# A change to a kernel

A Trainium2 kernel in Tile. Each change is traced through the code before it is run; then its result is given, and at the end why.

## The inputs

From the reference program:

~~~python
D_MODEL = 2048
BATCH = 1
SEQ = 256
DEPTH = 2
CHUNK = 64
EXPAND = 2
D_INNER = EXPAND * D_MODEL
HEAD_DIM = 128
N_HEADS = D_INNER // HEAD_DIM
N_LEFT_CHUNKS = 8
BAND = (N_LEFT_CHUNKS + 1) * CHUNK
REL_CLIP = 256
N_REL = 2 * REL_CLIP + 1
Q_BLOCK = 128
N_A_LAYERS = DEPTH // 2
N_B_LAYERS = DEPTH - N_A_LAYERS
EPS = 1e-6
NEG_INF = -1e30
kernel_name = "yoco_chunked_relbias_forgetting_attn"
_drawn_inputs = setup_inputs
def setup_inputs(seed: int = 0) -> dict:
    key = jax.random.key(seed)
    ks = jax.random.split(key, 16)
    f32 = jnp.float32
    d_scale = D_MODEL ** -0.5
    out_scale = 0.5 * D_INNER ** -0.5
    x = jax.random.normal(ks[0], (BATCH, SEQ, D_MODEL), f32)
    a_norm = 1.0 + 0.02 * jax.random.normal(ks[1], (N_A_LAYERS, D_MODEL), f32)
    a_w_in = d_scale * jax.random.normal(ks[2], (N_A_LAYERS, D_MODEL, 4 * D_INNER), f32)
    a_rel_bias = 0.1 * jax.random.normal(ks[3], (N_A_LAYERS, N_HEADS, N_REL), f32)
    a_w_out = out_scale * jax.random.normal(ks[4], (N_A_LAYERS, D_INNER, D_MODEL), f32)
    kv_norm = 1.0 + 0.02 * jax.random.normal(ks[5], (D_MODEL,), f32)
    kv_w = d_scale * jax.random.normal(ks[6], (D_MODEL, 2 * D_INNER), f32)
    f_w = d_scale * jax.random.normal(ks[7], (D_MODEL, N_HEADS), f32)
    f_b = jnp.linspace(1.0, 5.0, N_HEADS, dtype=f32) + 0.1 * jax.random.normal(ks[8], (N_HEADS,), f32)
    b_norm = 1.0 + 0.02 * jax.random.normal(ks[9], (N_B_LAYERS, D_MODEL), f32)
    b_w_in = d_scale * jax.random.normal(ks[10], (N_B_LAYERS, D_MODEL, 2 * D_INNER), f32)
    b_w_out = out_scale * jax.random.normal(ks[11], (N_B_LAYERS, D_INNER, D_MODEL), f32)
    final_norm = 1.0 + 0.02 * jax.random.normal(ks[12], (D_MODEL,), f32)
    return {"x": x, "a_norm": a_norm, "a_w_in": a_w_in, "a_rel_bias": a_rel_bias,
            "a_w_out": a_w_out, "kv_norm": kv_norm, "kv_w": kv_w, "f_w": f_w,
            "f_b": f_b, "b_norm": b_norm, "b_w_in": b_w_in, "b_w_out": b_w_out,
            "final_norm": final_norm}
def setup_inputs(seed=0):
    import zlib
    import numpy as np
    out = dict(_drawn_inputs(seed))
    spreads = {}
    factors = {'a_norm': 8.0,
     'a_rel_bias': 8.0,
     'kv_norm': 8.0,
     'f_w': 2.932,
     'b_norm': 8.0,
     'final_norm': 2.903}
    for name, (base, spread) in spreads.items():
        noise = np.random.default_rng([zlib.crc32(name.encode()), seed]).standard_normal(out[name].shape)
        drawn = base * np.exp(spread * noise) if base else spread * noise
        out[name] = __import__('jax').numpy.asarray(drawn.astype(out[name].dtype))
    for name, factor in factors.items():
        out[name] = (out[name] * factor).astype(out[name].dtype)
    return out
~~~

## The kernel

This version passes the check below.

~~~python
import numpy as np
from contextlib import ExitStack
import concourse.bass as bass
import concourse.tile as tile
from concourse import mybir
from concourse.masks import make_identity
from concourse._compat import with_exitstack
F32 = mybir.dt.float32
F32R = mybir.dt.float32r
AF = mybir.ActivationFunctionType
OP = mybir.AluOpType
AX = mybir.AxisListType
P = 128
S = 256
NT = S // P
D = 2048
DI = 4096
H = 32
DH = 128
CHUNK = 64
REL = 256
NREL = 2 * REL + 1
EPS = 1e-6
NEG = -1e30
SCALE = DH ** -0.5
KD = D // P
KI = DI // P
HG = 2
NG = H // HG
GC = HG * DH
UN = 512
KB = 2
SQ = 32
NQ = P // SQ
RAW = 3
SPLIT = 4
DEPTH = 3
LATE = 8
KEPT = 5
BIG = 8
TERMS = 8
QK_STEPS = {0: 1, 6: 1, 7: 2}
PV_STEPS = {0: 1, 6: 1, 7: 2}
B1_STEPS = {0: 1, 6: 1, 7: 2}
B2_STEPS = {0: 1, 6: 1, 7: 2}
XT_STEPS = {0: 1, 5: 1, 6: 1, 7: 1, 8: 1}
LAST_STEPS = {0: 1, 5: 1, 6: 1, 7: 1, 8: 1, 12: 1, 13: 1, 14: 1}
def r32(ap):
    return ap.bitcast(F32)
@with_exitstack
def trunk(ctx, tc, x, x_t, a_norm, a_w_in, a_rel, a_w_out, kv_norm, kv_w, f_w, f_b,
          b_norm, b_w_in, b_w_out, final_norm, out):
    nc = tc.nc
    pe, act, dve, pool, sp = nc.tensor, nc.scalar, nc.vector, nc.gpsimd, nc.sync
    const = ctx.enter_context(tc.tile_pool(name="const", bufs=1))
    big = ctx.enter_context(tc.tile_pool(name="big", bufs=16))
    stream = ctx.enter_context(tc.tile_pool(name="stream", bufs=3))
    att = ctx.enter_context(tc.tile_pool(name="att", bufs=1))
    small = ctx.enter_context(tc.tile_pool(name="small", bufs=2))
    ps_acc = ctx.enter_context(tc.tile_pool(name="ps_acc", bufs=4, space=bass.MemoryType.PSUM))
    ps_at = ctx.enter_context(tc.tile_pool(name="ps_at", bufs=4, space=bass.MemoryType.PSUM))
    dram = ctx.enter_context(tc.tile_pool(name="dram", bufs=1, space=bass.MemoryType.DRAM))
    def bank(name):
        return ps_at.tile([P, 512], F32, name=name, tag="at")
    def big_tile(shape, dt, name):
        return big.tile(shape, dt, name=name, tag="big")
    xf = x.rearrange("b (t p) d -> p (b t) d", p=P)
    of = out.rearrange("b (t p) d -> p (b t) d", p=P)
    ident = const.tile([P, P], F32, name="ident")
    make_identity(nc, ident)
    gain = const.tile([P, 3 * KD], F32, name="gain")
    warm = const.tile([P, 1], F32, name="warm")
    pool.memset(warm, 0.0)
    act.activation(warm, warm, AF.Exp)
    def load_gains(norms, k0, eng):
        n = len(norms) * KD
        grow = small.tile([2 * KD, P], F32, name=f"grow{k0}", tag="grow", bufs=1)
        for i, g in enumerate(norms):
            eng.dma_start(out=grow[i * KD:(i + 1) * KD, :], in_=g.rearrange("(k p) -> k p", p=P))
        ps = bank(f"gain_ps{k0}")
        pe.transpose(ps[:, :n], grow[:n], ident[:n, :n])
        return dve.tensor_copy(gain[:, k0:k0 + n], ps[:, :n])
    gain_a = load_gains([a_norm], 0, act)
    GA, GKV, GB = 0, KD, 2 * KD
    def rstd_of(ssq, name):
        v = small.tile([P, NT], F32, name=f"v_{name}", tag="rs_v")
        dve.tensor_scalar(v, ssq, 1.0 / D, EPS, op0=OP.mult, op1=OP.add)
        sd = small.tile([P, NT], F32, name=f"sd_{name}", tag="rs_sd")
        act.activation(sd, v, AF.Sqrt)
        y = small.tile([P, NT], F32, name=f"y_{name}", tag="rs_y")
        dve.reciprocal(y, sd)
        r = const.tile([P, NT], F32, name=f"rstd_{name}")
        e = small.tile([P, NT], F32, name=f"e_{name}", tag="rs_e")
        dve.tensor_mul(e, y, y)
        dve.tensor_mul(e, e, v)
        dve.tensor_scalar(e, e, -0.5, 1.5, op0=OP.mult, op1=OP.add)
        dve.tensor_mul(r, y, e)
        hr = const.tile([P, NT], F32, name=f"half_{name}")
        dve.tensor_scalar(hr, r, 0.5, None, op0=OP.mult)
        return r, hr
    class Stat:
        def __init__(self, name, n):
            self.hi = [big_tile([P, BIG, S], F32R, name=f"{name}h{i}") for i in range(n // BIG)]
            self.lo = [big_tile([P, BIG, S], F32R, name=f"{name}l{i}") for i in range(n // BIG)]
        def h(self, k):
            return self.hi[k // BIG][:, k % BIG, :]
        def l(self, k):
            return self.lo[k // BIG][:, k % BIG, :]
    def advance(side, n=1):
        if side is not None:
            for _ in range(n):
                next(side, None)
    def finish(side):
        advance(side, 99)
    made = []
    def split_x(dst, src_ps, k, g0, like=lambda v: v):
        hi, lo = like(dst.h(k)), like(dst.l(k))
        gk = gain[:, g0 + k:g0 + k + 1]
        made.append(act.activation(hi, src_ps, AF.Copy, scale=gk))
        dve.scalar_tensor_tensor(lo, src_ps, gk, r32(hi), op0=OP.mult, op1=OP.subtract)
    def x_to_T(src, k0, outs):
        banks = []
        for c in range(0, 4, 2):
            ps = bank(f"xT_{k0 + c}")
            for i in range(2):
                for t in range(NT):
                    pe.transpose(ps[:, i * S + t * P:i * S + (t + 1) * P],
                                 src[t][:, (c + i) * P:(c + i + 1) * P], ident)
            banks.append(ps)
        for c in range(4):
            for dst, g0 in outs:
                split_x(dst, banks[c // 2][:, c % 2 * S:(c % 2 + 1) * S], k0 + c, g0)
            yield
    done = []
    def mm3(acc, lhs, k, t, hi, lo, nk):
        ts = slice(t * P, (t + 1) * P)
        pe.matmul(acc[t], lhs.h(k)[:, ts], hi, start=k == 0, stop=False)
        pe.matmul(acc[t], lhs.h(k)[:, ts], lo, start=False, stop=False)
        done.append(pe.matmul(acc[t], lhs.l(k)[:, ts], hi, start=False, stop=k == nk - 1))
    class Feed:
        def __init__(self, specs):
            self.todo = ((spec, b) for spec in specs for b in range(spec["nk"] // KB))
            self.ready = []
            self.his, self.splits = [], []
        def load(self, spec, b):
            raw = stream.tile([P, KB, UN], F32, name=f"{spec['name']}_raw{b}", tag="raw", bufs=RAW)
            sp.dma_start(out=raw, in_=spec["w"][b])
            return raw
        def begin(self):
            spec, b = next(self.todo, (None, 0))
            return spec and (spec, b, self.load(spec, b))
        def prepare(self, begun=None):
            begun = begun or self.begin()
            if not begun:
                return
            spec, b, raw = begun
            nm, h = spec["name"], b - (spec["nk"] // KB - spec["late"])
            if 0 <= h < spec["kept"]:
                both = big_tile([P, 2, KB, UN], F32R, f"{nm}_keep{b}")
                hi, lo = both[:, 0], both[:, 1]
            else:
                hi = stream.tile([P, KB, UN], F32R, name=f"{nm}_hi{b}", tag="hi", bufs=SPLIT)
                lo = stream.tile([P, KB, UN], F32R, name=f"{nm}_lo{b}", tag="lo", bufs=SPLIT)
            self.his.append(act.activation(hi, raw, AF.Copy))
            self.splits.append(dve.tensor_sub(lo, raw, r32(hi)))
            self.ready.append((hi, lo))
        def fill(self):
            while len(self.ready) <= DEPTH:
                n = len(self.ready)
                self.prepare()
                if len(self.ready) == n:
                    break
        def get(self):
            self.fill()
            return self.ready.pop(0)
    def spec(name, w, nk, late=0, kept=0):
        return dict(name=name, w=w, nk=nk, late=late, kept=kept)
    specs = []
    for g in range(NG):
        specs.append(spec(f"aqk{g}", a_w_in[2 * g], KD))
        specs.append(spec(f"avg{g}", a_w_in[2 * g + 1], KD))
    for u in range(4):
        specs.append(spec(f"ao{u}", a_w_out[u], KI))
    for g in range(NG):
        specs.append(spec(f"bkv{g}", kv_w[g], KD))
        specs.append(spec(f"bqg{g}", b_w_in[g], KD))
    for u in range(4):
        last = u == 3
        specs.append(spec(f"bo{u}", b_w_out[u], KI, LATE if last else 0, KEPT if last else 0))
    feed = Feed(specs)
    order = iter(specs)
    def unit(lhs):
        sp_ = next(order)
        nk, nb = sp_["nk"], sp_["nk"] // KB
        acc = [ps_acc.tile([P, UN], F32, name=f"{sp_['name']}_acc{t}", tag="acc") for t in range(NT)]
        held = []
        for b in range(nb):
            hi, lo = feed.get()
            hold = b >= nb - sp_["late"]
            if hold:
                held.append((b, hi, lo))
            for j in range(KB):
                for t in range(1 if hold else NT):
                    mm3(acc, lhs, b * KB + j, t, hi[:, j], lo[:, j], nk)
            yield acc
        for b, hi, lo in held:
            for j in range(KB):
                mm3(acc, lhs, b * KB + j, 1, hi[:, j], lo[:, j], nk)
    def turn(src, n, name):
        y = att.tile([P, NQ, n, SQ], F32, name=f"{name}Y", tag="Y")
        dve.transpose(y, src.rearrange("p n (j u) -> p j n u", u=SQ))
        z = att.tile([P, NQ, n, SQ], F32, name=f"{name}Z", tag="Z")
        for i in range(NQ):
            for j in range(NQ):
                pool.dma_start(out=z[j * SQ:(j + 1) * SQ, i], in_=y[i * SQ:(i + 1) * SQ, j])
        return z
    def evac_scaled(acc, c0, c1, rs, dst):
        for t in range(NT):
            act.activation(dst[:, t], acc[t][:, c0:c1], AF.Copy, scale=rs[:, t:t + 1])
    def split(srcs, tag):
        n, nt = len(srcs), srcs[0].shape[1]
        hi = att.tile([P, n, nt * P], F32R, name=f"{tag}h", tag=f"{tag}h")
        lo = att.tile([P, n, nt * P], F32R, name=f"{tag}l", tag=f"{tag}l")
        for k, src in enumerate(srcs):
            h, l = (v[:, k].rearrange("p (t i u) -> p t i u", t=nt, u=SQ) for v in (hi, lo))
            act.activation(h, src, AF.Copy)
            dve.tensor_sub(l, src, r32(h))
        return hi, lo
    def dot3(out_, a, b, stop=True):
        pe.matmul(out_, a[0], b[0], start=True, stop=False)
        pe.matmul(out_, a[0], b[1], start=False, stop=False)
        pe.matmul(out_, a[1], b[0], start=False, stop=stop)
    def attention(g, bias1, bias0, qk, vg, half, ocat):
        z = turn(qk.rearrange("p t (c d) -> p (t c) d", d=DH), NT * 2 * HG, "qk")
        qkT = z.rearrange("p i (t c) u -> p c t i u", t=NT)
        yield
        kh, kl = split([qkT[:, HG + i] for i in range(HG)], "wide")
        qh, ql = split([qkT[:, i, 1:] for i in range(HG)], "q1")
        q0 = att.tile([P, HG, P], F32, name="q0", tag="oT")
        act.activation(q0.rearrange("p h (i u) -> p h i u", u=SQ),
                       qkT[:, :HG, 0], AF.Copy)
        yield
        s1p = bank("s1p")[:, :].rearrange("p (i s) -> p i s", i=HG)
        s0p = bank("s0p")[:, :HG * P].rearrange("p (i s) -> p i s", i=HG)
        for i in range(HG):
            dot3(s1p[:, i], (qh[:, i], ql[:, i]), (kh[:, i], kl[:, i]))
        for i in range(HG):
            pe.matmul(s0p[:, i], q0[:, i], qkT[:, HG + i, 0], start=True, stop=True)
        NB = 1 + NT
        sg = att.tile([P, HG * NB + NT * HG, P], F32, name="sg", tag="R")
        sv = sg[:, :HG * NB].rearrange("p (i c) k -> p i (c k)", i=HG)
        nm = small.tile([P, NT, HG], F32, name="nm")
        sm = small.tile([P, NT, HG], F32, name="sm")
        for t, sp_, s_, bias in ((1, s1p, sv[:, :, P:], bias1), (0, s0p, sv[:, :, :P], bias0)):
            dve.scalar_tensor_tensor(s_, sp_, SCALE, bias, op0=OP.mult, op1=OP.add)
            dve.tensor_reduce(nm[:, t], s_, axis=AX.X, op=OP.max, negate=True)
            for i in range(HG):
                act.activation(s_[:, i], s_[:, i], AF.Exp, bias=nm[:, t, i:i + 1],
                               accum_out=sm[:, t, i:i + 1])
            if t:
                yield
        yield
        c = small.tile([P, NT, HG], F32, name="csc")
        dve.reciprocal(c, sm)
        dve.tensor_mul(c, c, half[:, :, None].to_broadcast([P, NT, HG]))
        (vh, vl, v1), gs = vg()
        for t in range(NT):
            for i in range(HG):
                act.activation(sg[:, HG * NB + t * HG + i], gs[:, t, i * DH:(i + 1) * DH], AF.Copy,
                               scale=c[:, t, i:i + 1])
        z = turn(sg, HG * NB + NT * HG, "sg")
        pT = z[:, :, :HG * NB].rearrange("p i (h c) u -> p h c i u", h=HG)
        gT = z[:, :, HG * NB:].rearrange("p i (t h) u -> p h t i u", t=NT)
        yield
        ph, pl = split([pT[:, i, :NT] for i in range(HG)], "wide")
        yield
        op = bank("op").rearrange("p (i s) -> p i s", i=HG)
        for i in range(HG):
            cols = slice(i * DH, (i + 1) * DH)
            dot3(op[:, i], (vh[:, cols], vl[:, cols]), (ph[:, i], pl[:, i]), False)
            pe.matmul(op[:, i, P:], v1[:, cols], pT[:, i, NT], start=False, stop=True)
        yield
        oT = att.tile([P, HG, S], F32, name="oT", tag="oT")
        for i in range(HG):
            dve.tensor_mul(*(v[:, i].rearrange("p (t i u) -> p t i u", t=NT, u=SQ) for v in (oT, op)), gT[:, i])
        h0 = g * HG
        hi = ocat.hi[h0 // BIG][:, h0 % BIG:h0 % BIG + HG, :]
        lo = ocat.lo[h0 // BIG][:, h0 % BIG:h0 % BIG + HG, :]
        act.activation(hi, oT, AF.Copy)
        dve.tensor_sub(lo, oT, r32(hi))
        yield
    def v_split(acc, c0, rs):
        hi = att.tile([P, GC], F32R, name="vh")
        lo = att.tile([P, GC], F32R, name="vl")
        v1 = att.tile([P, GC], F32, name="v1")
        src = acc[0][:, c0:c0 + GC]
        act.activation(hi, src, AF.Copy, scale=rs[:, 0:1])
        dve.scalar_tensor_tensor(lo, src, rs[:, 0:1], r32(hi), op0=OP.mult, op1=OP.subtract)
        act.activation(v1, acc[1][:, c0:c0 + GC], AF.Copy, scale=rs[:, 1:2])
        return hi, lo, v1
    def rows(n, name):
        return att.tile([P, NT, n], F32, name=name, tag="R")
    def gate_from(acc, c0, half):
        gs = att.tile([P, NT, GC], F32, name="gs")
        for t in range(NT):
            th = gs[:, t]
            act.activation(th, acc[t][:, c0:c0 + GC], AF.Tanh, scale=half[:, t:t + 1])
            dve.scalar_tensor_tensor(gs[:, t], th, 1.0, acc[t][:, c0:c0 + GC], op0=OP.add, op1=OP.mult)
        return gs
    xT = Stat("xT", KD)
    xr = [big_tile([P, BIG, S], F32, name=f"xr{i}") for i in range(KD // BIG)]
    xs = [big_tile([P, D], F32, name=f"x{t}") for t in range(NT)]
    ssq = const.tile([P, NT, 4], F32, name="ssq")
    def load_xT(k0, k1):
        sp.dma_start(out=xr[k0 // BIG][:, k0 % BIG:k0 % BIG + k1 - k0], in_=x_t[:, k0:k1])
    def split_xT(k0, k1):
        for k in range(k0, k1):
            split_x(xT, xr[k // BIG][:, k % BIG], k, GA)
    def norm_a():
        junk = att.tile([P, UN], F32, name="junk", tag="tb")
        for q in range(4):
            cs = slice(q * UN, (q + 1) * UN)
            for t in range(NT):
                dve.scalar_tensor_tensor(junk, xs[t][:, cs], 1.0, xs[t][:, cs],
                                         op0=OP.mult, op1=OP.mult, accum_out=ssq[:, t, q:q + 1])
        tot = const.tile([P, NT], F32, name="tot")
        dve.tensor_reduce(tot, ssq, axis=AX.X, op=OP.add)
        return rstd_of(tot, "a")
    def first():
        for k in range(4, KD, 2):
            split_xT(k, k + 2)
            yield
        for t in range(NT):
            sp.dma_start(out=xs[t], in_=xf[:, t])
        yield
    with tc.issue_after(gain_a.ins):
        load_xT(0, 2)
        raw0 = feed.begin()
        load_xT(2, 4)
        split_xT(0, 1)
        with tc.issue_after(made[-1].ins):
            feed.prepare(raw0)
        split_xT(1, 2)
        raw1 = feed.begin()
        load_xT(4, 8)
        split_xT(2, 4)
        feed.prepare(raw1)
        feed.prepare()
        load_xT(8, 12)
        feed.prepare()
        load_xT(12, 16)
    ahead = first()
    oA = Stat("oA", KI)
    def side_a(g, accs):
        tb = att.tile([P, HG, S], F32, name="tb", tag="tb")
        for lo_, hi_, c0 in ((0, CHUNK, CHUNK), (CHUNK, P, 0)):
            sp.dma_start(out=tb[lo_:hi_, :, c0:], in_=bass.AP(
                tensor=a_rel.tensor, offset=a_rel.offset + g * HG * NREL + REL + 1 - P + lo_ + c0,
                ap=[[1, hi_ - lo_], [NREL, HG], [1, S - c0]]))
        pool.memset(tb[:CHUNK, :, :CHUNK], NEG)
        bias1 = tb[:, :, ::-1]
        bias0 = tb[:, :, P - 1::-1]
        qk = rows(UN, "qk")
        evac_scaled(accs["qk"], 0, UN, rsA, qk)
        yield
        def vg():
            return accs["v"], accs["g"]
        yield from attention(g, bias1, bias0, qk, vg, halfA, oA)
    def close_vg(accs):
        accs["v"] = v_split(accs["vg"], 0, rsA)
        accs["g"] = gate_from(accs["vg"], GC, halfA)
    def drive(gen, side, steps, at=None, do=None):
        acc = None
        for i, acc in enumerate(gen):
            advance(side, steps.get(i, 0))
            if i == at:
                do()
        return acc
    prev = None
    for g in range(NG):
        accs = {}
        accs["qk"] = drive(unit(xT),
                           prev if g else ahead, PV_STEPS if g else {i: 1 for i in range(7)})
        if g == 0:
            load_gains([kv_norm, b_norm], KD, sp)
            with tc.issue_after(feed.splits[6].ins):
                rsA, halfA = norm_a()
        finish(prev)
        prev = side_a(g, accs)
        advance(prev)
        accs["vg"] = drive(unit(xT), prev, QK_STEPS)
        close_vg(accs)
    x1d = dram.tile([P, NT, D], F32, name="x1d")
    ssq1 = const.tile([P, NT, 4], F32, name="ssq1")
    xkv = Stat("xkv", KD)
    xb = Stat("xb", KD)
    def x1_to_T(xin, u):
        z = turn(xin.rearrange("p t (c d) -> p (t c) d", d=P), NT * 4, "xin")
        xinT = z.rearrange("p i (t c) u -> p c t i u", t=NT)
        yield
        for i in range(4):
            for dst, g0 in ((xkv, GKV), (xb, GB)):
                for t in range(NT):
                    split_x(dst, xinT[:, i, t], u * 4 + i, g0,
                            lambda v: v[:, t * P:(t + 1) * P].rearrange("p (i u) -> p i u", u=SQ))
            yield
    def xin_loader(src, cs):
        held = []
        def load():
            held.append(att.tile([P, NT, UN], F32, name="xin", tag="R"))
            sp.dma_start(out=held[0], in_=src[:, :, cs])
        return load, held
    for u in range(4):
        cs = slice(u * UN, (u + 1) * UN)
        load, xin = xin_loader(xf, cs)
        acc = drive(unit(oA), prev, XT_STEPS if u else PV_STEPS, 8, load)
        finish(prev)
        xin = xin[0]
        prev = None
        for t in range(NT):
            dve.tensor_add(xin[:, t], acc[t], xin[:, t])
            sp.dma_start(out=x1d[:, t, cs], in_=xin[:, t])
        if u < 3:
            prev = x1_to_T(xin, u)
        else:
            finish(x_to_T([xin[:, t] for t in range(NT)], u * 4, [(xkv, GKV), (xb, GB)]))
        for t in range(NT):
            act.activation(att.tile([P, UN], F32, name="junk", tag="tb"), xin[:, t], AF.Square, accum_out=ssq1[:, t, u:u + 1])
    tot1 = const.tile([P, NT], F32, name="tot1")
    dve.tensor_reduce(tot1, ssq1, axis=AX.X, op=OP.add)
    rsB, halfB = rstd_of(tot1, "b")
    fw = att.tile([P, KD, H], F32, name="fw", tag="tb")
    sp.dma_start(out=fw, in_=f_w.rearrange("(k p) h -> p k h", p=P))
    fwh = att.tile([P, KD, H], F32R, name="fwh", tag="wideh")
    fwl = att.tile([P, KD, H], F32R, name="fwl", tag="widel")
    act.activation(fwh, fw, AF.Copy)
    dve.tensor_sub(fwl, fw, r32(fwh))
    fb = const.tile([P, H], F32, name="fb")
    sp.dma_start(out=fb, in_=bass.AP(tensor=f_b.tensor, offset=f_b.offset, ap=[[0, P], [1, H]]))
    cum = const.tile([P, NT, H], F32, name="cum")
    cumd = dram.tile([H, S], F32, name="cumd")
    def forget():
        zp = bank("zp")[:H, :S]
        for k in range(KD):
            pe.matmul(zp, fwh[:, k], xkv.h(k), start=k == 0, stop=False)
            pe.matmul(zp, fwl[:, k], xkv.h(k), start=False, stop=False)
            pe.matmul(zp, fwh[:, k], xkv.l(k), start=False, stop=k == KD - 1)
        zT = const.tile([H, S], F32, name="cTs")
        act.activation(zT, zp, AF.Copy)
        yield
        ps = bank("fps")
        for t in range(NT):
            pe.transpose(ps[:, t * H:(t + 1) * H], zT[:, t * P:(t + 1) * P], ident[:H, :H])
        n = NT * H
        wt = att.tile([P, 6, n], F32, name="f_work", tag="tb")
        w = {nm: wt[:, i] for i, nm in enumerate(("z", "a", "e", "s", "s2", "q"))}
        w["l"] = const.tile([P, n], F32, name="f_l")
        for t in range(NT):
            dve.scalar_tensor_tensor(w["z"][:, t * H:(t + 1) * H], ps[:, t * H:(t + 1) * H],
                                     rsB[:, t:t + 1], fb, op0=OP.mult, op1=OP.add)
        dve.scalar_tensor_tensor(w["a"], w["z"], -1.0, w["z"], op0=OP.mult, op1=OP.max)
        act.activation(w["e"], w["a"], AF.Exp, scale=-1.0)
        dve.tensor_scalar(w["s2"], w["e"], 2.0, None, op0=OP.add)
        dve.reciprocal(w["s"], w["s2"])
        dve.tensor_mul(w["s"], w["s"], w["e"])
        dve.tensor_mul(w["s2"], w["s"], w["s"])
        dve.tensor_scalar(w["q"], w["s2"], 1.0 / (2 * TERMS + 1), None, op0=OP.mult)
        for i in range(TERMS - 1, 0, -1):
            dve.scalar_tensor_tensor(w["q"], w["q"], 1.0 / (2 * i + 1), w["s2"], op0=OP.add, op1=OP.mult)
        dve.scalar_tensor_tensor(w["q"], w["q"], 1.0, w["s"], op0=OP.add, op1=OP.mult)
        dve.tensor_scalar(w["a"], w["z"], 0.0, None, op0=OP.min)
        dve.scalar_tensor_tensor(w["l"], w["q"], -2.0, w["a"], op0=OP.mult, op1=OP.add)
        yield
        triu = att.tile([P, P], F32, name="triu", tag="vh")
        pool.memset(triu, 1.0)
        pool.affine_select(out=triu, in_=triu, compare_op=OP.is_ge, fill=0.0, base=0,
                           pattern=[[1, P]], channel_multiplier=-1)
        ones = att.tile([P, P], F32, name="ones", tag="vl")
        pool.memset(ones, 1.0)
        cp = bank("cp")
        for t in range(NT):
            for c in range(t + 1):
                pe.matmul(cp[:, t * H:(t + 1) * H], triu if c == t else ones, w["l"][:, c * H:(c + 1) * H],
                          start=c == 0, stop=c == t)
        dve.tensor_copy(cum, cp[:, :n].rearrange("p (t h) -> p t h", t=NT))
        yield
        cT = bank("cT")
        for t in range(NT):
            pe.transpose(cT[:H, t * P:(t + 1) * P], cum[:, t], ident)
        dve.tensor_copy(zT, cT[:H, :S])
        sp.dma_start(out=cumd, in_=zT)
        yield
    oB = Stat("oB", KI)
    def side_b(g, accs):
        cb = att.tile([P, HG, S], F32, name="cb", tag="tb")
        sp.dma_start(out=cb, in_=bass.AP(tensor=cumd.tensor, offset=cumd.offset + g * HG * S,
                                           ap=[[0, P], [S, HG], [1, S]]))
        d0 = att.tile([P, HG, P], F32, name="d0")
        for i in range(HG):
            h = g * HG + i
            act.activation(d0[:, i], cb[:, i, :P], AF.Identity, bias=cum[:, 0, h:h + 1], scale=-1.0)
            act.activation(cb[:, i], cb[:, i], AF.Identity, bias=cum[:, 1, h:h + 1], scale=-1.0)
        for ap in (cb[:, :, P:], d0):
            pool.affine_select(out=ap, in_=ap, compare_op=OP.is_ge, fill=NEG, base=0,
                               pattern=[[0, HG], [-1, P]], channel_multiplier=1)
        qk = rows(UN, "qk")
        evac_scaled(accs["kv"], 0, GC, rsB, qk[:, :, GC:])
        v = v_split(accs["kv"], GC, rsB)
        evac_scaled(accs["qg"], 0, GC, rsB, qk[:, :, :GC])
        gs = gate_from(accs["qg"], GC, halfB)
        yield
        yield from attention(g, cb, d0, qk, lambda: (v, gs), halfB, oB)
    prev = None
    fg = forget()
    for g in range(NG):
        accs = {}
        accs["kv"] = drive(unit(xkv), prev, B1_STEPS)
        accs["qg"] = drive(unit(xb),
                           prev if g else fg, B2_STEPS if g else {1: 1, 2: 1, 4: 1, 6: 1})
        finish(prev)
        prev = side_b(g, accs)
        advance(prev, 1)
    gfin = big_tile([P, D], F32, name="gfin")
    sp.dma_start(out=gfin, in_=bass.AP(tensor=final_norm.tensor, offset=final_norm.offset, ap=[[0, P], [1, D]]))
    ssq2 = const.tile([P, NT, 4], F32, name="ssq2")
    xg = [big_tile([P, D], F32, name=f"xg{t}") for t in range(NT)]
    def residual(acc, xin, u, t):
        cs = slice(u * UN, (u + 1) * UN)
        dve.tensor_add(xin[:, t], acc[t], xin[:, t])
        act.activation(att.tile([P, UN], F32, name="junk", tag="tb"), xin[:, t], AF.Square,
                       accum_out=ssq2[:, t, u:u + 1])
        dve.scalar_tensor_tensor(xg[t][:, cs], xin[:, t], -0.5, gfin[:, cs], op0=OP.mult, op1=OP.mult)
    part = const.tile([P, NT], F32, name="part")
    def norm_head():
        dve.tensor_reduce(part, ssq2[:, :, :3], axis=AX.X, op=OP.add)
        dve.tensor_scalar(part, part, 1.0 / D, EPS, op0=OP.mult, op1=OP.add)
    def finish_tile(t):
        w = small.tile([P, 5], F32, name=f"fin{t}", tag="fin")
        v, sd, y, e, r = (w[:, i:i + 1] for i in range(5))
        dve.tensor_scalar(v, ssq2[:, t, 3:4], 1.0 / D, part[:, t:t + 1], op0=OP.mult, op1=OP.add)
        act.activation(sd, v, AF.Sqrt)
        dve.reciprocal(y, sd)
        dve.scalar_tensor_tensor(e, y, v, y, op0=OP.mult, op1=OP.mult)
        dve.scalar_tensor_tensor(r, e, -3.0, y, op0=OP.add, op1=OP.mult)
        for u in range(4):
            cs = slice(u * UN, (u + 1) * UN)
            if u % 2:
                act.activation(xg[t][:, cs], xg[t][:, cs], AF.Copy, scale=r)
            else:
                dve.tensor_scalar(xg[t][:, cs], xg[t][:, cs], r, None, op0=OP.mult)
            sp.dma_start(out=of[:, t, cs], in_=xg[t][:, cs])
    for u in range(4):
        load, xin = xin_loader(x1d, slice(u * UN, (u + 1) * UN))
        last = u == 3
        acc = drive(unit(oB), prev, LAST_STEPS, 9, load)
        finish(prev)
        xin = xin[0]
        prev = None
        for t in range(NT):
            residual(acc, xin, u, t)
            if u == 2 and t == 1:
                norm_head()
            if last:
                finish_tile(t)
_INS = ["x", "x_t", "a_norm", "a_w_in", "a_rel_bias", "a_w_out", "kv_norm", "kv_w", "f_w", "f_b",
        "b_norm", "b_w_in", "b_w_out", "final_norm"]
def _units(w, starts):
    k = w.shape[0] // P
    out = []
    for parts in starts:
        n = UN // len(parts)
        cols = np.concatenate([w[:, c:c + n] for c in parts], axis=1)
        out.append(cols.reshape(k // KB, KB, P, UN).transpose(0, 2, 1, 3))
    return np.ascontiguousarray(np.stack(out))
def kernel(**inputs):
    import concourse.bacc as bacc
    from concourse.bass_utils import run_bass_kernel_spmd
    given = {n: np.asarray(a) for n, a in inputs.items()}
    for name in ("a_norm", "a_w_in", "a_rel_bias", "a_w_out", "b_norm", "b_w_in", "b_w_out"):
        given[name] = given[name].reshape(given[name].shape[1:])
    given["x_t"] = given["x"].reshape(S, KD, P).transpose(2, 1, 0)
    pairs = [[i * DI + g * GC, (i + 1) * DI + g * GC] for g in range(NG) for i in (0, 2)]
    given["a_w_in"] = _units(given["a_w_in"], pairs)
    for name in ("kv_w", "b_w_in"):
        given[name] = _units(given[name], pairs[::2])
    for name in ("a_w_out", "b_w_out"):
        given[name] = _units(given[name], [[u * UN] for u in range(4)])
    nc = bacc.Bacc("TRN2", target_bir_lowering=False, num_devices=1)
    arrays, args = {}, []
    for name in _INS:
        a = np.ascontiguousarray(given[name])
        arrays[f"in_{name}"] = a
        args.append(nc.dram_tensor(f"in_{name}", a.shape, mybir.dt.from_np(a.dtype), kind="ExternalInput").ap())
    o = nc.dram_tensor("out_0", (1, S, D), F32, kind="ExternalOutput").ap()
    with tile.TileContext(nc) as tc:
        trunk(tc, *args, o)
    r = run_bass_kernel_spmd(nc, [arrays], core_ids=[0])
    return r.results[0]["out_0"]
~~~

## The check

Each version is built for the chip and then run in the instruction-level simulator with its race detector on. The run must end, and the outputs must be finite and agree with the reference within bounds. A version can fail by a data race, a semaphore race, a deadlock, NaN or inf, wrong values, a read of memory that it has not written, or a refusal by the build. The simulator fills memory that was never written with NaN and refuses most reads of bytes that still belong to an earlier tile. Tile gives a tile its slot at its first write; tiles of one tag take their slots in the order in which the code first writes them, while other ready work may be reordered; a deadlock over slots is found when the kernel is built. The race detector takes semaphore waits and drains, with what follows from them, as order. Queue order serves between TensorE's matmuls and transposes, except in the row-tile case below; on another engine it does not order a compute instruction's write after an earlier compute instruction's read, whatever the distance. It also counts as data races, when nothing orders them, two engines on one PSUM bank and 32-partition quadrant, reads included; two matmuls from different row tiles of one tiling mode into one bank and quadrant; and two Pool instructions in which different Q7 cores both read or both write the same 16 partitions, the cores being counted from each operand's start partition. A wait on an engine's compute instruction covers its earlier compute instructions. Most reads of SBUF or PSUM bytes last written under another tensor's name are refused, padding included.

## Change 1, to the kernel above

~~~diff
--- before.py
+++ after.py
@@ -7,6 +7,7 @@
 from concourse._compat import with_exitstack
 F32 = mybir.dt.float32
 F32R = mybir.dt.float32r
+BF16 = mybir.dt.bfloat16
 AF = mybir.ActivationFunctionType
 OP = mybir.AluOpType
 AX = mybir.AxisListType
@@ -39,17 +40,16 @@
 KEPT = 5
 BIG = 8
 TERMS = 8
+HEAT = 9
+WAIT = 8
 QK_STEPS = {0: 1, 6: 1, 7: 2}
 PV_STEPS = {0: 1, 6: 1, 7: 2}
 B1_STEPS = {0: 1, 6: 1, 7: 2}
 B2_STEPS = {0: 1, 6: 1, 7: 2}
-XT_STEPS = {0: 1, 5: 1, 6: 1, 7: 1, 8: 1}
-LAST_STEPS = {0: 1, 5: 1, 6: 1, 7: 1, 8: 1, 12: 1, 13: 1, 14: 1}
 def r32(ap):
     return ap.bitcast(F32)
 @with_exitstack
-def trunk(ctx, tc, x, x_t, a_norm, a_w_in, a_rel, a_w_out, kv_norm, kv_w, f_w, f_b,
-          b_norm, b_w_in, b_w_out, final_norm, out):
+def trunk(ctx, tc, x, x_t, gains, a_w_in, a_rel, a_w_out, kv_w, f_w, f_b, b_w_in, b_w_out, final_norm, out):
     nc = tc.nc
     pe, act, dve, pool, sp = nc.tensor, nc.scalar, nc.vector, nc.gpsimd, nc.sync
     const = ctx.enter_context(tc.tile_pool(name="const", bufs=1))
@@ -69,18 +69,14 @@
     ident = const.tile([P, P], F32, name="ident")
     make_identity(nc, ident)
     gain = const.tile([P, 3 * KD], F32, name="gain")
-    warm = const.tile([P, 1], F32, name="warm")
-    pool.memset(warm, 0.0)
-    act.activation(warm, warm, AF.Exp)
-    def load_gains(norms, k0, eng):
-        n = len(norms) * KD
-        grow = small.tile([2 * KD, P], F32, name=f"grow{k0}", tag="grow", bufs=1)
-        for i, g in enumerate(norms):
-            eng.dma_start(out=grow[i * KD:(i + 1) * KD, :], in_=g.rearrange("(k p) -> k p", p=P))
-        ps = bank(f"gain_ps{k0}")
-        pe.transpose(ps[:, :n], grow[:n], ident[:n, :n])
-        return dve.tensor_copy(gain[:, k0:k0 + n], ps[:, :n])
-    gain_a = load_gains([a_norm], 0, act)
+    act.dma_start(out=gain, in_=gains)
+    def heat(n):
+        z = const.tile([P, P + UN], BF16, name="zeros")
+        dve.memset(z, 0.0)
+        ps = bank("heat")
+        for i in range(n):
+            pe.matmul(ps, z[:, :P], z[:, P:], start=i == 0, stop=i == n - 1)
+    heat(HEAT)
     GA, GKV, GB = 0, KD, 2 * KD
     def rstd_of(ssq, name):
         v = small.tile([P, NT], F32, name=f"v_{name}", tag="rs_v")
@@ -112,11 +108,13 @@
                 next(side, None)
     def finish(side):
         advance(side, 99)
-    made = []
-    def split_x(dst, src_ps, k, g0, like=lambda v: v):
+    def split_x(dst, src_ps, k, g0, like=lambda v: v, by_dve=False):
         hi, lo = like(dst.h(k)), like(dst.l(k))
         gk = gain[:, g0 + k:g0 + k + 1]
-        made.append(act.activation(hi, src_ps, AF.Copy, scale=gk))
+        if by_dve:
+            dve.tensor_scalar(hi, src_ps, gk, None, op0=OP.mult)
+        else:
+            act.activation(hi, src_ps, AF.Copy, scale=gk)
         dve.scalar_tensor_tensor(lo, src_ps, gk, r32(hi), op0=OP.mult, op1=OP.subtract)
     def x_to_T(src, k0, outs):
         banks = []
@@ -138,22 +136,25 @@
         pe.matmul(acc[t], lhs.h(k)[:, ts], lo, start=False, stop=False)
         done.append(pe.matmul(acc[t], lhs.l(k)[:, ts], hi, start=False, stop=k == nk - 1))
     class Feed:
-        def __init__(self, specs):
-            self.todo = ((spec, b) for spec in specs for b in range(spec["nk"] // KB))
-            self.ready = []
-            self.his, self.splits = [], []
-        def load(self, spec, b):
+        def __init__(self, todo):
+            self.todo = iter(todo)
+            self.ready, self.loaded = [], []
+            self.splits = []
+        def load(self, spec, b, first):
             raw = stream.tile([P, KB, UN], F32, name=f"{spec['name']}_raw{b}", tag="raw", bufs=RAW)
-            sp.dma_start(out=raw, in_=spec["w"][b])
+            for j in range(KB) if first else [slice(None)]:
+                sp.dma_start(out=raw[:, j], in_=spec["w"][b][:, j])
             return raw
-        def begin(self):
+        def begin(self, first=False):
             spec, b = next(self.todo, (None, 0))
-            return spec and (spec, b, self.load(spec, b))
-        def prepare(self, begun=None):
-            begun = begun or self.begin()
-            if not begun:
+            if spec:
+                self.loaded.append((spec, b, self.load(spec, b, first)))
+        def prepare(self, ahead=True, parts=(slice(None),)):
+            if not self.loaded:
+                self.begin()
+            if not self.loaded:
                 return
-            spec, b, raw = begun
+            spec, b, raw = self.loaded.pop(0)
             nm, h = spec["name"], b - (spec["nk"] // KB - spec["late"])
             if 0 <= h < spec["kept"]:
                 both = big_tile([P, 2, KB, UN], F32R, f"{nm}_keep{b}")
@@ -161,9 +162,15 @@
             else:
                 hi = stream.tile([P, KB, UN], F32R, name=f"{nm}_hi{b}", tag="hi", bufs=SPLIT)
                 lo = stream.tile([P, KB, UN], F32R, name=f"{nm}_lo{b}", tag="lo", bufs=SPLIT)
-            self.his.append(act.activation(hi, raw, AF.Copy))
-            self.splits.append(dve.tensor_sub(lo, raw, r32(hi)))
+            for j in parts:
+                act.activation(hi[:, j], raw[:, j], AF.Copy)
+                self.splits.append(dve.tensor_sub(lo[:, j], raw[:, j], r32(hi[:, j])))
             self.ready.append((hi, lo))
+            while ahead and len(self.loaded) < RAW:
+                n = len(self.loaded)
+                self.begin()
+                if len(self.loaded) == n:
+                    break
         def fill(self):
             while len(self.ready) <= DEPTH:
                 n = len(self.ready)
@@ -175,37 +182,70 @@
             return self.ready.pop(0)
     def spec(name, w, nk, late=0, kept=0):
         return dict(name=name, w=w, nk=nk, late=late, kept=kept)
-    specs = []
+    def whole(spec):
+        return [(spec, b) for b in range(spec["nk"] // KB)]
+    qkvg, todo = [], []
     for g in range(NG):
-        specs.append(spec(f"aqk{g}", a_w_in[2 * g], KD))
-        specs.append(spec(f"avg{g}", a_w_in[2 * g + 1], KD))
-    for u in range(4):
-        specs.append(spec(f"ao{u}", a_w_out[u], KI))
+        qkvg.append(spec(f"aqk{g}", a_w_in[2 * g], KD))
+        qkvg.append(spec(f"avg{g}", a_w_in[2 * g + 1], KD))
+    ao = [spec(f"ao{u}", a_w_out[u], KI) for u in range(4)]
+    for sp_ in qkvg + ao:
+        todo += whole(sp_)
     for g in range(NG):
-        specs.append(spec(f"bkv{g}", kv_w[g], KD))
-        specs.append(spec(f"bqg{g}", b_w_in[g], KD))
-    for u in range(4):
-        last = u == 3
-        specs.append(spec(f"bo{u}", b_w_out[u], KI, LATE if last else 0, KEPT if last else 0))
-    feed = Feed(specs)
-    order = iter(specs)
-    def unit(lhs):
-        sp_ = next(order)
-        nk, nb = sp_["nk"], sp_["nk"] // KB
-        acc = [ps_acc.tile([P, UN], F32, name=f"{sp_['name']}_acc{t}", tag="acc") for t in range(NT)]
-        held = []
-        for b in range(nb):
+        qkvg.append(spec(f"bkv{g}", kv_w[g], KD))
+        qkvg.append(spec(f"bqg{g}", b_w_in[g], KD))
+    bo = [spec(f"bo{u}", b_w_out[u], KI, LATE if u == 3 else 0, KEPT if u == 3 else 0) for u in range(4)]
+    for sp_ in qkvg[2 * NG:]:
+        todo += whole(sp_)
+    ao_order = [i for sp_ in ao for i in whole(sp_)]
+    bo_order = [i for sp_ in bo for i in whole(sp_)]
+    bo_order.insert(KI // KB + WAIT, bo_order.pop(KI // KB - 1))
+    todo += bo_order
+    feed = Feed(todo)
+    order = iter(qkvg)
+    class Unit:
+        def __init__(self, lhs, sp_):
+            self.lhs, self.nk, self.late = lhs, sp_["nk"], sp_["late"]
+            self.acc = [ps_acc.tile([P, UN], F32, name=f"{sp_['name']}_acc{t}", tag="acc") for t in range(NT)]
+            self.held, self.left = [], self.nk // KB
+        def step(self, b):
             hi, lo = feed.get()
-            hold = b >= nb - sp_["late"]
+            hold = b >= self.nk // KB - self.late
             if hold:
-                held.append((b, hi, lo))
+                self.held.append((b, hi, lo))
             for j in range(KB):
                 for t in range(1 if hold else NT):
-                    mm3(acc, lhs, b * KB + j, t, hi[:, j], lo[:, j], nk)
-            yield acc
-        for b, hi, lo in held:
-            for j in range(KB):
-                mm3(acc, lhs, b * KB + j, 1, hi[:, j], lo[:, j], nk)
+                    mm3(self.acc, self.lhs, b * KB + j, t, hi[:, j], lo[:, j], self.nk)
+            self.left -= 1
+            if not self.left:
+                for b, hi, lo in self.held:
+                    for j in range(KB):
+                        mm3(self.acc, self.lhs, b * KB + j, 1, hi[:, j], lo[:, j], self.nk)
+    def unit(lhs):
+        u = Unit(lhs, next(order))
+        for b in range(u.nk // KB):
+            u.step(b)
+            yield u.acc
+    def project(lhs, order, begun, closed, sides):
+        units = {}
+        for sp_, b in order:
+            u = int(sp_["name"][-1])
+            if u not in units:
+                units[u] = Unit(lhs, sp_)
+            units[u].step(b)
+            begun(u, b)
+            for side, steps in sides:
+                if steps:
+                    steps[0] -= 1
+                    while steps and steps[0] <= 0:
+                        next(side, None)
+                        steps.pop(0)
+            if not units[u].left:
+                more = closed(u, units[u].acc)
+                if more:
+                    sides.append(more)
+        for side, _ in sides:
+            finish(side)
     def turn(src, n, name):
         y = att.tile([P, NQ, n, SQ], F32, name=f"{name}Y", tag="Y")
         dve.transpose(y, src.rearrange("p n (j u) -> p j n u", u=SQ))
@@ -311,11 +351,11 @@
     xr = [big_tile([P, BIG, S], F32, name=f"xr{i}") for i in range(KD // BIG)]
     xs = [big_tile([P, D], F32, name=f"x{t}") for t in range(NT)]
     ssq = const.tile([P, NT, 4], F32, name="ssq")
-    def load_xT(k0, k1):
-        sp.dma_start(out=xr[k0 // BIG][:, k0 % BIG:k0 % BIG + k1 - k0], in_=x_t[:, k0:k1])
-    def split_xT(k0, k1):
+    def load_xT(k0, k1, eng=sp):
+        eng.dma_start(out=xr[k0 // BIG][:, k0 % BIG:k0 % BIG + k1 - k0], in_=x_t[:, k0:k1])
+    def split_xT(k0, k1, by_dve=False):
         for k in range(k0, k1):
-            split_x(xT, xr[k // BIG][:, k % BIG], k, GA)
+            split_x(xT, xr[k // BIG][:, k % BIG], k, GA, by_dve=by_dve)
     def norm_a():
         junk = att.tile([P, UN], F32, name="junk", tag="tb")
         for q in range(4):
@@ -333,22 +373,23 @@
         for t in range(NT):
             sp.dma_start(out=xs[t], in_=xf[:, t])
         yield
-    with tc.issue_after(gain_a.ins):
-        load_xT(0, 2)
-        raw0 = feed.begin()
-        load_xT(2, 4)
-        split_xT(0, 1)
-        with tc.issue_after(made[-1].ins):
-            feed.prepare(raw0)
-        split_xT(1, 2)
-        raw1 = feed.begin()
-        load_xT(4, 8)
-        split_xT(2, 4)
-        feed.prepare(raw1)
-        feed.prepare()
-        load_xT(8, 12)
-        feed.prepare()
-        load_xT(12, 16)
+    load_xT(0, 2, act)
+    feed.begin(True)
+    load_xT(2, 4)
+    feed.begin()
+    split_xT(0, 1, True)
+    feed.prepare(False, range(KB))
+    split_xT(1, 2, True)
+    load_xT(4, 8)
+    feed.begin()
+    split_xT(2, 4)
+    feed.prepare(False)
+    feed.begin()
+    load_xT(8, 12)
+    feed.prepare(False)
+    feed.begin()
+    load_xT(12, 16)
+    feed.prepare()
     ahead = first()
     oA = Stat("oA", KI)
     def side_a(g, accs):
@@ -369,12 +410,10 @@
     def close_vg(accs):
         accs["v"] = v_split(accs["vg"], 0, rsA)
         accs["g"] = gate_from(accs["vg"], GC, halfA)
-    def drive(gen, side, steps, at=None, do=None):
+    def drive(gen, side, steps):
         acc = None
         for i, acc in enumerate(gen):
             advance(side, steps.get(i, 0))
-            if i == at:
-                do()
         return acc
     prev = None
     for g in range(NG):
@@ -382,7 +421,6 @@
         accs["qk"] = drive(unit(xT),
                            prev if g else ahead, PV_STEPS if g else {i: 1 for i in range(7)})
         if g == 0:
-            load_gains([kv_norm, b_norm], KD, sp)
             with tc.issue_after(feed.splits[6].ins):
                 rsA, halfA = norm_a()
         finish(prev)
@@ -404,28 +442,29 @@
                     split_x(dst, xinT[:, i, t], u * 4 + i, g0,
                             lambda v: v[:, t * P:(t + 1) * P].rearrange("p (i u) -> p i u", u=SQ))
             yield
-    def xin_loader(src, cs):
-        held = []
-        def load():
-            held.append(att.tile([P, NT, UN], F32, name="xin", tag="R"))
-            sp.dma_start(out=held[0], in_=src[:, :, cs])
-        return load, held
-    for u in range(4):
-        cs = slice(u * UN, (u + 1) * UN)
-        load, xin = xin_loader(xf, cs)
-        acc = drive(unit(oA), prev, XT_STEPS if u else PV_STEPS, 8, load)
-        finish(prev)
-        xin = xin[0]
-        prev = None
+    xins = {}
+    def load_xin(src, u):
+        xins[u] = att.tile([P, NT, UN], F32, name="xin", tag="R")
+        sp.dma_start(out=xins[u], in_=src[:, :, u * UN:(u + 1) * UN])
+    def ao_begun(u, b):
+        if b == 11:
+            load_xin(xf, u)
+    def ao_closed(u, acc):
+        cs, xin = slice(u * UN, (u + 1) * UN), xins.pop(u)
         for t in range(NT):
             dve.tensor_add(xin[:, t], acc[t], xin[:, t])
             sp.dma_start(out=x1d[:, t, cs], in_=xin[:, t])
+        more = None
         if u < 3:
-            prev = x1_to_T(xin, u)
+            more = x1_to_T(xin, u)
+            next(more)
         else:
             finish(x_to_T([xin[:, t] for t in range(NT)], u * 4, [(xkv, GKV), (xb, GB)]))
         for t in range(NT):
-            act.activation(att.tile([P, UN], F32, name="junk", tag="tb"), xin[:, t], AF.Square, accum_out=ssq1[:, t, u:u + 1])
+            act.activation(att.tile([P, UN], F32, name="junk", tag="tb"), xin[:, t], AF.Square,
+                           accum_out=ssq1[:, t, u:u + 1])
+        return more and (more, [7, 1, 1, 1])
+    project(oA, ao_order, ao_begun, ao_closed, [(prev, [1, 7, 1, 1])])
     tot1 = const.tile([P, NT], F32, name="tot1")
     dve.tensor_reduce(tot1, ssq1, axis=AX.X, op=OP.add)
     rsB, halfB = rstd_of(tot1, "b")
@@ -548,22 +587,21 @@
                 act.activation(xg[t][:, cs], xg[t][:, cs], AF.Copy, scale=r)
             else:
                 dve.tensor_scalar(xg[t][:, cs], xg[t][:, cs], r, None, op0=OP.mult)
-            sp.dma_start(out=of[:, t, cs], in_=xg[t][:, cs])
-    for u in range(4):
-        load, xin = xin_loader(x1d, slice(u * UN, (u + 1) * UN))
-        last = u == 3
-        acc = drive(unit(oB), prev, LAST_STEPS, 9, load)
-        finish(prev)
-        xin = xin[0]
-        prev = None
+            (act if u % 2 else sp).dma_start(out=of[:, t, cs], in_=xg[t][:, cs])
+    def bo_begun(u, b):
+        if b == (11 if u else 14):
+            load_xin(x1d, u)
+    def bo_closed(u, acc):
+        xin = xins.pop(u)
         for t in range(NT):
             residual(acc, xin, u, t)
             if u == 2 and t == 1:
                 norm_head()
-            if last:
+            if u == 3:
                 finish_tile(t)
-_INS = ["x", "x_t", "a_norm", "a_w_in", "a_rel_bias", "a_w_out", "kv_norm", "kv_w", "f_w", "f_b",
-        "b_norm", "b_w_in", "b_w_out", "final_norm"]
+    project(oB, bo_order, bo_begun, bo_closed, [(prev, [1, 6, 1, 1, 1, 7, 1, 1])])
+_INS = ["x", "x_t", "gains", "a_w_in", "a_rel_bias", "a_w_out", "kv_w", "f_w", "f_b", "b_w_in", "b_w_out",
+        "final_norm"]
 def _units(w, starts):
     k = w.shape[0] // P
     out = []
@@ -578,6 +616,8 @@
     given = {n: np.asarray(a) for n, a in inputs.items()}
     for name in ("a_norm", "a_w_in", "a_rel_bias", "a_w_out", "b_norm", "b_w_in", "b_w_out"):
         given[name] = given[name].reshape(given[name].shape[1:])
+    norms = np.stack([given[n].reshape(KD, P) for n in ("a_norm", "kv_norm", "b_norm")])
+    given["gains"] = norms.transpose(2, 0, 1).reshape(P, 3 * KD)
     given["x_t"] = given["x"].reshape(S, KD, P).transpose(2, 1, 0)
     pairs = [[i * DI + g * GC, (i + 1) * DI + g * GC] for g in range(NG) for i in (0, 2)]
     given["a_w_in"] = _units(given["a_w_in"], pairs)
~~~

### Trace

1. Hunks in order.
- a. `BF16`, `HEAT = 9`, `WAIT = 8` added; `XT_STEPS` and `LAST_STEPS` removed; `gains` replaces three norm inputs.
- b. `warm` and `load_gains` removed; `gain` is loaded by `act.dma_start`; `heat` adds const tile `zeros` [128, 640] bf16 and a bank of tag "at".
- c. `split_x` gains `by_dve` (DVE writes the F32R `hi`).
- d. `Feed` gains `loaded`, a prefetch up to `RAW` (tag "raw", 3 slots), a first load per j, and `parts`.
- e. `todo` order; `bo_order` is permuted; `Unit` and `project` (tag "acc", 4 banks).
- f. `load_xT` takes an engine; the prologue is rewritten; `issue_after(gain_a)` is gone; `feed.splits[6]` is kept.
- g. ao loop becomes `project`, with `load_xin` (tag "R", 1 slot) at b == 11.
- h. bo loop becomes `project`; odd output stores go through `act`.
- i. Host builds `gains`.

2. Gains. `norms[i,k,p]` transposed (2,0,1) gives `gains[p, i*16+k]`, matching `gain[:, g0 + k]` with GA=0, GKV=16, GB=32. It is fp32 to fp32 on the ACT queue, so no cast. One DMA writes all 48 columns before any reader. `grow` and `gain_ps` leave with their own waits; `ident` is still read by later transposes.

3. `heat`. `dve.memset(z, 0.0)` covers all 640 columns. The matmul has lhsT [128,128], rhs [128,512] and an fp32 output of one bank. `start` is on i=0 and `stop` on i=8. Both operands are bf16 and the sum is in fp32 PSUM. The bank has no reader and is released after the last matmul, before any other "at" tile is needed. SBUF grows by 1280 bytes per partition, less `grow` (512) and `warm`. The base total is: big 16×8 KiB = 128, stream 3×4 + 4×4 + 4×4 = 44, att about 30 (Y 5, Z 5, R 5, tb 2, wideh 2, widel 2, q1h 1, q1l 1, oT 2, vh/vl/v1 3, gs 2, d0 1 = 31), so 203 KiB. This is within 5 KiB of the limit, so bytes follow. Main pools: 207,872. Const: ident 512, gain 192, fb 128, cum 256, cTs 1024, f_l 256, zeros 1280, about ten tiny tiles at 32 = 320, so 3,968. Small: about eight tags × 2 × 32 = 512. The total is about 212,350 against about 212,800 (about 208 KiB), so it fits by about 450 bytes. The exact padding is not printed, so this remains a risk.

4. `by_dve`. `dve.tensor_scalar(hi, src_ps, gk, None, op0=OP.mult)` writes F32R from DVE; `lo` is then `src*gk - r32(hi)`, so hi+lo is the product however hi rounds. The source is SBUF `xr` and the scalar is an fp32 [P,1] pointer starting at partition 0, as the input does. The same-engine read of `hi` is a tracked read after write.

5. Raw slots. Prologue: begin b0, b1; prepare b0 in two parts; begin b2; prepare b1; begin b3; prepare b2; begin b4; prepare b3, which then prefetches b5 and b6. So loaded = [4,5,6] and ready = [0..3]. Raw b3 needs b0's slot, whose readers were traced earlier. Raw b6 needs b3's, just prepared. Can a raw DMA wait on a later-traced release? `loaded` never exceeds 3 unprepared tiles, so each new raw reuses one already split in program order. The hi/lo pattern is unchanged: `fill` tops ready to 4, then pops. At first `get`, ready = 4, so no prepare. At the second, ready = 3, so b4 is prepared into b0's slot, whose matmuls are traced. That closes it.

6. `feed.splits[6]`: the parts add one entry, so index 6 is block 5's subtraction. It is traced during unit 0 and precedes `norm_a`; the edge points backward.

7. Feed order against consumption. `todo` is the A qkvg, ao, the B qkvg, then `bo_order`. `order = iter(qkvg)` yields 32 A specs, then 32 B specs. `project` walks `ao_order` and the same `bo_order` list. `int(name[-1])` gives 0..3. They agree.

8. ao sides. After `advance(prev)` and QK_STEPS (4 steps), the last `side_a` has run: its first yield, then after turn, after split, inside t=1, after the loop. Four steps remain: the sg turn, the split, op, and the oT write. Steps [1,7,1,1]: b=0 fires the turn. The 7 is decremented from b=1 and reaches 0 at b=7 (split). b=8 issues op and b=9 writes oT into `oA`. That group is g=15, so h0=30 and chunks 30 and 31, read at b=15. The write at b=9 precedes it. "R": `sg` is last read by the transpose at b=0, and `xin` comes at b=11.

9. `ao_closed`, u<3. The adds, then `next(more)` traces the turn, then the Squares. Steps [7,1,1,1] start on the next item: b=6,7,8,9 of unit u+1 run the four split steps. `xin` u is released after the Squares, before the b=11 load. Z of xin u is finished at b=9, before the next turn. For u=3, `x_to_T` finishes at once, so all 16 chunks of `xkv` and `xb` are written. Big slots: xT 4, xr 2, xs 2, oA 8 make 16. xkv and xb reuse xT, xr and xs, which are dead by then.

10. bo order. Index 15 (bo0, b15) is popped and inserted at 24. The sequence is bo0 b0–14 (items 0–14), bo1 b0–8 (items 15–23), bo0 b15 (item 24), bo1 b9–15.
The side: `side_b` has done only its first yield, so 8 steps remain. Steps [1,6,1,1,1,7,1,1] fire at items 0, 6, 7, 8, 9 (sg turn), 16, 17, 18 (oT write). Chunks 30 and 31 of `oB` are written at item 18 and first read at item 24. bo1 b15 comes later still.

11. "R" in bo. `sg` is written at items 7–9 and read last at item 9; xin 0 loads at item 14. xin 0 is consumed at item 24 in `bo_closed`. xin 1 loads at bo1 b11, item 27, after that release. There is no circular wait.

12. "acc". bo0 and bo1 are live together: 4 banks, each group in its own bank, so `start` flags do not interfere. bo0 takes the kv15 pair and bo1 the qg15 pair; both were evacuated in `advance(prev, 1)`. bo2 takes bo0's banks after item 24. bo0's `stop` falls at k=31, its last issued chunk, and `start` at k=0.

13. bo3 late blocks. b=8..15 are held; h=0..4 go to big tiles and b=13,14,15 hold 3 of 4 hi/lo slots with no block after them. Big count: oB 8, gfin 1, xg 2, keep 5 = 16, with xkv and xb dead. The held matmuls are issued inside `step` when `left` hits 0, before `closed`. Keep tiles are prepared during bo3, long after.

14. Output stores on `act`: fp32 SBUF to DRAM, disjoint columns. Each reads `xg` just written by ACT; Tile tracks that dependency and emits the wait. The Trainium skill, "DMA: Bandwidth & Descriptors", lists ACT as an HWDGE issuer for plain copies.

15. Weighing. No read precedes its write, no slot cycle arises, and the new operands are legal. The riskiest new access is bo0 b15 reading `oB` chunks 30 and 31; it is closed by `bo_order.insert(KI // KB + WAIT, ...)` placing it at item 24, after the write at item 18. The remaining possibility is SBUF space, with a margin of several hundred bytes. The forecast is a pass.

Verdict before the run: it passes the check (chance of passing: 77 in 100).

### Result

The version passed the check. It also gave the right result on a Trainium2 chip.

## Why change 1 passed

A near version read memory that it had not written, or went out of bounds:

~~~text
RuntimeError: Attempt to read data for sbuf tensor oBh3_8183 (id: 1400) accessed memory that's potentially conflicting with
  - oAh3_155 (line 66, id: 36)
~~~

From that version to this one:

~~~diff
--- before.py
+++ after.py
@@ -200,5 +200,5 @@
     ao_order = [i for sp_ in ao for i in whole(sp_)]
     bo_order = [i for sp_ in bo for i in whole(sp_)]
-    bo_order.insert(KI // P // KB + WAIT, bo_order.pop(KI // P // KB - 1))
+    bo_order.insert(KI // KB + WAIT, bo_order.pop(KI // KB - 1))
     todo += bo_order
     feed = Feed(todo)
~~~

The rule comes from the code: `oB` chunks 30 and 31, held in `oBh3`, must be written before a block with b = 15 reads them. The check refuses most reads of bytes still under an earlier tile's name.

The steps `[1, 6, 1, 1, 1, 7, 1, 1]` fire after items 0, 6, 7, 8, 9, 16, 17 and 18, so the last group writes those chunks at item 18. `bo_order.insert(KI // KB + WAIT, bo_order.pop(KI // KB - 1))` moves (bo0, b15) from index 15 to index 24, after that write. The original kernel was protected by `LAST_STEPS`, whose last step falls at block 14.

In the near version `KI // P // KB` is 32 // 128 // 2 = 0, so `pop(-1)` takes (bo3, b15) and inserts it at index 8. `mm3` then reads `lhs.h(30)` at item 8, and (bo0, b15) reads it again at item 16, both before the write. `oBh3` has had its slot since group 12 wrote chunks 24 and 25, but chunks 30 and 31 still hold `oAh3` bytes, the pair that the message names. The message names no instruction; the reader is likely the item 8 matmul. Plain order, with b15 at item 15, would also read too early (not run).

The trace in hindsight. Step 10 decided it: it placed the write of chunks 30 and 31 at item 18 and the first read at item 24, and step 15 named the `bo_order.insert` line as what closes that risk. Both numbers hold on a recount.

Step 3 rested on a guess: the padding and the limit of about 208 KiB are not printed with the kernel; its sum recounts to 212,352 bytes, several hundred under the limit. The successful build settles that doubt. Step 4 did not test whether a DVE `tensor_scalar` may write F32R; the build and the run on the chip settle it.

To carry over. When a change reorders the blocks of a projection that overlaps a generator still producing its input, evaluate the `pop` and `insert` indices with the real constants, and number both the item at which the last chunk is written and the first item that reads it.
